# A change to a kernel

A Trainium2 kernel in raw Bass. Each change is traced through the code before it is run; then its result is given, and at the end why.

## The inputs

From the reference program:

~~~python
D_MODEL = 1024
BATCH = 1
SEQ = 1024
DEPTH = 1
DEC_BATCH = 8
DEC_SEQ = 1
PAST_LEN = 8192
PAGE_SIZE = 128
D_MIX = D_MODEL
D_HGRN = D_MIX // 2
D_S5 = D_MIX - D_HGRN
HGRN_HEAD_DIM = 128
HGRN_HEADS = D_HGRN // HGRN_HEAD_DIM
HGRN_CHUNK = 64
S5_GROUP_CH = 16
S5_GROUPS = D_S5 // S5_GROUP_CH
S5_STATE = 64
D_FF = ((8 * D_MODEL // 3 + 127) // 128) * 128
CONV_W = 3
D_IN_PROJ = 4 * D_HGRN + D_S5
ALPHA = (2 * DEPTH) ** 0.25
BETA = (8 * DEPTH) ** -0.25
LN_EPS = 1e-5
RMS_EPS = 1e-6
F_FLOOR = 1e-20
kernel_name = "hymba_hgrn2_s5_convffn_deepnorm_step"
~~~

The reference program's inputs, by name, type and shape:

~~~text
x_prompt: float32 [1, 1024, 1024]
x_sample: float32 [8, 1, 1024]
state_hgrn: float32 [1, 8, 4, 128, 128]
state_s5_re: float32 [1, 8, 32, 64]
state_s5_im: float32 [1, 8, 32, 64]
cache_ffn_conv: float32 [1, 8, 2, 5632]
w_in: float32 [1, 1024, 2560]
hgrn_lb_logits: float32 [1, 512]
hgrn_norm_g: float32 [1, 128]
s5_lambda_re: float32 [1, 32, 64]
s5_lambda_im: float32 [1, 32, 64]
s5_log_dt: float32 [1, 32]
s5_b_re: float32 [1, 32, 64, 16]
s5_b_im: float32 [1, 32, 64, 16]
s5_c_re: float32 [1, 32, 16, 64]
s5_c_im: float32 [1, 32, 16, 64]
s5_d: float32 [1, 512]
w_glu: float32 [1, 512, 512]
w_out: float32 [1, 1024, 1024]
ln1_g: float32 [1, 1024]
ln1_b: float32 [1, 1024]
w_ffn_up: float32 [1, 1024, 5632]
ffn_conv_w: float32 [1, 3, 5632]
ffn_conv_b: float32 [1, 5632]
w_ffn_down: float32 [1, 2816, 1024]
ln2_g: float32 [1, 1024]
ln2_b: float32 [1, 1024]
~~~

## The kernel

This version passes the check below. Parts that the changes do not touch are left out, as marked.

~~~python
import concourse.bass as bass
from concourse import mybir
from contextlib import ExitStack
F32 = mybir.dt.float32
F32R = mybir.dt.float32r
ALU = mybir.AluOpType
ACT = mybir.ActivationFunctionType
P = 128
D = 1024
KD = D // P
TP = 1024
NS = 8
T = TP + NS
NB = 3
CW = T // NB
# ... lines 16 to 18 left out
FF = 2816
JT = FF // P
G = 32
GC = G // HEADS
PR = GC // 2
SS = 64
L = 8
NL = TP // L
UC = NS + NL + NS
HC = NS + 1 + NL
ALPHA = 2.0 ** 0.25
# ... lines 30 to 37 stand in the diff
INV_TWO_PI = 0.15915494309189535
ROUND = 12582912.0
PI_SAFE = 3.1415925
U_N, F_N, GLU_N, OUT_N, FFN_N = 0, 4, 16, 20, 22
# ... lines 42 to 44 left out
HELD = 2 * NB
ACT_LEVEL = 6
LAST_BANKS = [3 * m + b for m, b in LAST[:HELD]]
# ... lines 48 to 53 left out
DIRECT = (14, 15)
# ... lines 55 to 83 left out
        last = len(rows_of(n)) - 1
# ... lines 85 to 108 left out
        elif step in ("a+", "b+"):
# ... lines 110 to 114 left out
        elif step in ("kt", "kv", "o"):
            o.append((step, h - 1))
        elif step in ("f0", "f1", "f2"):
# ... lines 118 to 153 left out
        elif step in ("zh", "zl"):
# ... lines 155 to 179 left out
        for step, slot in zip(S5_STEPS, S5_SLOTS[c]):
# ... lines 181 to 235 left out
        elif s[0] in parts:
# ... lines 237 to 241 left out
    return i % 6 if i else 6 + AHEAD_BANK
# ... lines 243 to 256 stand in the diff
        out += [("up", j0), ("down", q)] + [("up", j) for j in range(j0 + 1, j0 + nk)]
    return out + [("last", len(PARTS) - 1)]
STAGES = stages()
def weights_of(stage):
    kind, j = stage
    if kind == "up":
        return [("tile", j, s) for s in range(2)] if j < PLAIN else [("combo", j, x) for x in PREPARED]
    return [(kind, j, m) for m in range(KD)]
JOBS = [w for st in STAGES[1:] for w in weights_of(st)]
HI_COUNT = {w: i + 1 for i, w in enumerate(JOBS)}
LO_COUNT = {w: i + 1 for kinds in (("combo",), ("tile", "down", "last")) for i, w in enumerate(w for w in JOBS if w[0] in kinds)}
SUM_COUNT = {("combo", j, x): len(SUMS) * (j - PLAIN) + i + 1 for j in range(PLAIN, JT) for i, x in enumerate(SUMS)}
def group_count(j, name):
    return len(GROUPS) * (j - PLAIN) + [g for g, _ in GROUPS].index(name) + 1
def piece_count(j, name):
    return len(PIECES) * (j - PLAIN) + PIECES.index(name) + 1
def mix_count(j, name):
    return len(MIXES) * (j - PLAIN) + MIXES.index(name) + 1
def part_of(j):
    return max(q for q, (j0, _) in enumerate(PARTS) if j0 <= j)
# ... lines 277 to 286 left out
LOAD = load_numbers()
def slots_of(w):
    kind, j, x = w
    if kind == "combo":
        return [COMBOS.index(x)]
    if kind == "tile":
        return [4 * j + 2 * x, 4 * j + 2 * x + 1]
    return [2 * (x % 4), 2 * (x % 4) + 1]
def slot_users():
    before, user = {}, {}
# ... lines 297 to 305 left out
class Lane:
    def __init__(self, eng, own):
        self.eng, self.own, self.count, self.last = eng, own, {}, None
    def __call__(self, ins, event=None, by=1):
# ... lines 310 to 313 left out
        sem = self.own if event is None else event
        ins.then_inc(sem, by)
        key = id(sem)
        self.count[key] = self.count.get(key, 0) + by
        self.last = (sem, self.count[key])
# ... lines 319 to 323 left out
def layer(nc, xT, w_units, w_v, w_glu, w_out, w_up, w_dn, s5q, s5p, dskip, lbl, normg, lnp, convp, s0, cache_old,
          yT, hp, s5st, cache_new, hs, cache_row0):
    ctx = ExitStack()
    with ctx:
        def sb(name, shape, dt=F32, c=ctx):
            return c.enter_context(nc.sbuf_tensor(name, shape, dt))
        def sem(name):
            return ctx.enter_context(nc.semaphore(name))
        XH, XL = sb("XH", [P, KD, T], F32R), sb("XL", [P, KD, T], F32R)
        raw = [sb(f"raw{i}", [P, KD * P]) for i in range(2)]
        wh = [sb(f"wh{i}", [P, KD * P], F32R) for i in range(2)]
        p0 = ExitStack()
        WS = [sb(f"WS{i}", [P, KD * P], F32, p0) for i in range(2)]
# ... lines 337 to 344 left out
        psum = ctx.enter_context(nc.psum_tensor("psum", [P, 8, 512], F32))
# ... lines 346 to 357 left out
        E = sb("E", [P, 2, PR, NL], F32, pa)
# ... lines 359 to 380 left out
        FZ, Q, SG, K, QP, DP, SC = ([even[x], odd[x]] for x in ("FZ", "Q", "SG", "K", "QP", "DP", "SC"))
# ... lines 382 to 394 left out
        TR = sb("TR", [P, KD, T], F32R, p2)
        p2.close()
        R = sb("R", [P, KD, T])
# ... lines 398 to 401 left out
        WOL = [sb(f"WOL{m}", [P, KD * P], F32R, p2) for m in range(2, KD)]
# ... lines 403 to 409 stand in the diff
        p2.close()
# ... lines 411 to 417 stand in the diff
        yscr = nc.dram_tensor("yscr", [HEADS, P, GC * (NS + NL)], F32).ap()
# ... lines 419 to 421 left out
        def sems(names):
            return (sem(x) for x in names.split())
        def two(name):
            return [sem(f"{name}{i}") for i in range(2)]
# ... lines 426 to 450 left out
        acc1, mean1, xc1, sq1, sq1_low, sq_high = sems("acc1 mean1 xc1 sq1 sq1_low sq_high")
# ... lines 452 to 455 left out
        cp_in, cache_out = two("cp_in"), two("cache_out")
        halo, u_full, h0_ready, conv_done, silu_done = sems("halo u_full h0_ready conv_done silu_done")
        a_ready, a_hi, a_lo, row0_out = sems("a_ready a_hi a_lo row0_out")
# ... lines 459 to 465 stand in the diff
        block = ctx.enter_context(nc.Block())
        def banks(slot):
            return psum[:, 3 * slot:3 * slot + 3, 0:CW]
# ... lines 469 to 485 left out
        def blk(b):
            return slice(CW * b, CW * b + CW)
# ... lines 488 to 493 left out
        def half(buf, slot):
            return buf[slot // 2][:, HW * (slot % 2):HW * (slot % 2) + HW]
        def raw_half(x):
            i = int(x[2]) - 1
            return raw[int(x[1]) - 1][:, HW * i:HW * i + HW]
        def in_raw(n):
            return loaded[n % 2], 16 * (n // 2 + 1)
        def used(w):
            kind, j, x = w
            if kind == "combo":
                return group_done, group_count(j, [g for g, c in GROUPS if c == x][-1])
            if kind == "tile":
# ... lines 506 to 533 stand in the diff
            if n < OUT_N:
# ... lines 535 to 539 left out
        def _(sp):
# ... lines 541 to 548 left out
            def store_unit(n):
                sp.wait_ge(*evacuated(n))
                dst = uscr[n] if n < F_N else fscr[n - F_N]
# ... lines 552 to 682 left out
            def weights_in(w):
# ... lines 684 to 686 left out
                if kind == "up":
                    src, width = w_up[2 * j + x], KD * P
                else:
                    j0, nk = PARTS[j]
                    src, width = w_dn[x, :, j0 * P:(j0 + nk) * P], nk * P
# ... lines 692 to 696 left out
            def store_cache(j):
                for s in range(2):
                    sp.wait_ge(*full(j, s))
                    sp.dma_start(cache_new[2 * j + s], ub[s][:, TP:2 + T]).then_inc(cache_out[s], 16)
            def residual_in(q, m):
                if q == 0:
# ... lines 703 to 717 stand in the diff
                sp.dma_start(rscr[m], staged(m)).then_inc(rs_out[STAGE[m]], 16)
# ... lines 719 to 724 left out
            for b0, b1 in ((0, 2), (2, NB)):
                sp.wait_ge(x1_hi, KD * b1)
                for m in range(KD):
                    sp.dma_start(rscr[m][:, CW * b0:CW * b1], R[:, m, CW * b0:CW * b1]).then_inc(r_saved[b0 // 2], 16)
            for (kind, j), before, nxt in zip(STAGES[1:], STAGES, STAGES[2:] + [None]):
                if kind == "up":
                    weights_in((nxt[0], nxt[1], 0))
                    conv_params(j, 0)
                    if before[0] == "up":
                        store_cache(j - 1)
                    weights_in((nxt[0], nxt[1], 1))
# ... lines 736 to 766 stand in the diff
                    for m in range(KD):
                        sp.wait_ge(*stored_down(j - 1, m))
                    sp.wait_ge(group_done, group_count(JT - 1, GROUPS[-1][0]))
                    for m in range(KD):
                        if m >= 4:
                            weights_in(("last", j, m))
                        sp.dma_start(R[:, m, :], rscr[m]).then_inc(row_in[m], 16)
# ... lines 774 to 786 left out
        def _(act):
# ... lines 788 to 965 left out
            def hi(w):
                kind, j, x = w
                for u in BEFORE[w]:
                    if u == ("tile", 0, 0) or u == ("tile", 0, 1):
                        act.wait_ge(mm_done, FFN_N + u[2] + 1)
                    else:
                        act.wait_ge(*used(u))
                if kind == "combo" and x[0] == "A":
                    act.wait_ge(*in_raw(LOAD["up", j, int(x[1]) - 1]))
                    dst, src = half(wh, COMBOS.index(x)), raw_half(x)
                elif kind == "combo":
                    act.wait_ge(w_sum, SUM_COUNT[w])
                    i = COMBOS.index(x)
                    dst, src = half(wh, i), half(WS, i)
                elif kind == "tile":
                    act.wait_ge(*in_raw(LOAD["up", j, x]))
                    dst, src = wh[2 * j + x][:, :], raw[x][:, :]
                else:
                    act.wait_ge(*in_raw(LOAD[w]))
                    n = PARTS[j][1] * P
                    dst, src = wh[x % 4][:, 0:n], raw[x % 2][:, 0:n]
                act.activation(dst, src, ACT.Copy).then_inc(w_hi, 1)
# ... lines 988 to 1015 left out
            def evacuate_tile(j, s):
# ... lines 1017 to 1026 left out
                act.activation(b3(ub[s][:, 2:2 + T]), banks(s), ACT.Copy).then_inc(u_full, 1)
                act.activation(b3(hb[s][:, :]), banks(s), ACT.Identity, scale=cp[s][:, 2:3], bias=cp[s][:, 3:4]).then_inc(h_full[s], 1)
# ... lines 1029 to 1040 stand in the diff
                act.activation(hb[1][:, :], hb[1][:, :], ACT.Silu).then_inc(silu_done, 1)
            def gated_hi(j):
                q = part_of(j)
# ... lines 1044 to 1054 stand in the diff
                evacuate_tile(0, s)
            for (kind, j), before, nxt in zip(STAGES[1:], STAGES, STAGES[2:] + [None]):
# ... lines 1057 to 1114 stand in the diff
                        act.wait_ge(*stored_down(before[1], 7))
                    tap(j, 1)
                elif kind == "down":
                    silu(before[1])
                    for m in range(4, KD):
                        hi(("down", j, m))
                    for w in todo:
# ... lines 1122 to 1127 stand in the diff
                            gated_hi(JT - 1)
                        act.wait_ge(*in_raw(LOAD["last", j, m]))
                        n = PARTS[j][1] * P
                        act.activation(XH[:, m, 0:n], raw[m % 2][:, 0:n], ACT.Copy).then_inc(w_hi, 1)
            exp_and_ln()
            for s in range(2):
                act.wait_ge(cache_out[s], 16 * JT)
# ... lines 1135 to 1261 left out
        def _(pe):
# ... lines 1263 to 1508 left out
            def three(bank, w, k, xh, xl, start, stop, go_on=False):
                w_h, w_l = w
                for p_, (a, x) in enumerate(((w_h, xh), (w_h, xl), (w_l, xh))):
                    ins = nc.tensor.matmul(psum[:, bank, 0:CW], a[:, k * P:(k + 1) * P], x, start=(start and p_ == 0), stop=(stop and p_ == 2),
                                           skip_group_check=go_on)
                return ins
            def plain_pair(j):
                for s in range(2):
                    pe.wait_ge(*low_done(("tile", j, s)))
                    pe.wait_ge(h_full[s], j)
                    w = wh[2 * j + s], wl[2 * j + s]
                    for k in range(KD):
                        for b in range(NB):
# ... lines 1522 to 1577 stand in the diff
                for m in range(KD):
# ... lines 1579 to 1588 stand in the diff
                        for b in range(NB):
                            last = three(3 * (m % 2) + b, (wh[m % 4], wl[m % 4]), k, AH[:, k, blk(b)], AL[:, k, blk(b)], k == 0, k == nk - 1)
# ... lines 1591 to 1599 left out
            def group(i, ks):
                m, b = LAST[i]
                bank = LAST_BANKS[i % HELD]
# ... lines 1603 to 1610 stand in the diff
            def mean(b):
# ... lines 1612 to 1616 left out
                nc.tensor.matmul(psum[:, 6, 0:CW], ones_ln[:, :], R[:, KD - 1, blk(b)], start=False, stop=True).then_inc(mean2, 1)
            def variance(b):
# ... lines 1619 to 1623 left out
                nc.tensor.matmul(psum[:, 7, 0:CW], ones_ln[:, :], sqacc[:, 1, :], start=False, stop=True).then_inc(var2, 1)
            for i in range(HELD):
                m, b = LAST[i]
# ... lines 1627 to 1641 stand in the diff
                    pe.wait_ge(*low_done(("last", q, m)))
                pe.wait_ge(last_evac, i - HELD + 1)
# ... lines 1644 to 1660 left out
        def _(dve):
# ... lines 1662 to 2027 left out
            def scale_x1(b):
                def low(m):
                    dve.wait_ge(x1_hi, KD * b + m + 1)
                    me(TT(XL[:, m, blk(b)], R[:, m, blk(b)], XH[:, m, blk(b)].bitcast(F32), ALU.subtract), x1_lo)
# ... lines 2032 to 2058 left out
            scale_x1(NB - 1)
            me(dve.memset(ub[0][:, 0:2], 0.0))
# ... lines 2061 to 2079 stand in the diff
                for u in BEFORE["combo", j, x]:
                    if u == ("tile", 0, 0) or u == ("tile", 0, 1):
                        dve.wait_ge(mm_done, FFN_N + u[2] + 1)
                    else:
                        dve.wait_ge(*used(u))
                dst = half(WS, slot)
                s2, s3 = half(WS, COMBOS.index("S2")), half(WS, COMBOS.index("S3"))
                if x == "S3":
                    for s in range(2):
                        dve.wait_ge(*in_raw(LOAD["up", j, s]))
                    a, b_, op = raw_half("A11"), raw_half("A21"), ALU.subtract
                elif x == "S2":
                    dve.wait_ge(w_sum, SUM_COUNT["combo", j, "S3"])
                    a, b_, op = raw_half("A22"), s3, ALU.subtract
                elif x == "S1":
                    a, b_, op = raw_half("A21"), raw_half("A22"), ALU.add
                else:
                    dve.wait_ge(w_sum, SUM_COUNT["combo", j, "S2"])
                    a, b_, op = raw_half("A12"), s2, ALU.subtract
                TT(dst, a, b_, op).then_inc(w_sum, 1)
            def low_up(j, x):
                dve.wait_ge(w_hi, HI_COUNT["combo", j, x])
                i = COMBOS.index(x)
                src = raw_half(x) if x[0] == "A" else half(WS, i)
                TT(half(wl, i), src, half(wh, i).bitcast(F32), ALU.subtract).then_inc(c_lo, 1)
# ... lines 2105 to 2111 stand in the diff
                dve.wait_ge(cp_in[s], 16 * (j + 1))
                h_, u_, w = hb[s], ub[s], cp[s]
                STT(h_[:, 0:TP], u_[:, 1:1 + TP], w[:, 1:2], h_[:, 0:TP], ALU.mult, ALU.add)
                STT(h_[:, TP:T], w[:, 12:20], w[:, 1:2], h_[:, TP:T], ALU.mult, ALU.add).then_inc(h0_ready, 1)
                dve.wait_ge(h0_ready, 2 * j + s + 1)
                STT(h_[:, 0:TP], u_[:, 0:TP], w[:, 0:1], h_[:, 0:TP], ALU.mult, ALU.add)
# ... lines 2118 to 2188 stand in the diff
                    for m in range(KD):
                        dve.wait_ge(down_done, KD * j + m + 1)
                        dve.wait_ge(stage_in[STAGE[m]], 16 * (staged_before(j, m) + 2))
# ... lines 2192 to 2195 left out
                            TT(r, r, banks(m % 2), ALU.add).then_inc(down_evac, 1)
                        if m == 0:
# ... lines 2198 to 2213 stand in the diff
            def center(b):
# ... lines 2215 to 2262 left out
    up = [t + JT * s for t in range(JT) for s in range(2)]
# ... lines 2264 to 2296 left out
    down = [2 * t + s for s in range(2) for t in range(JT)]
    rows = cn[down].reshape(2 * FF, 2 + NS).T
# ... lines 2299 to 2303 left out
~~~

## The check

Each version is built for the chip and then run in the instruction-level simulator with its race detector on. The run must end, and the outputs must be finite and agree with the reference within bounds. A version can fail by a data race, a semaphore race, a deadlock, NaN or inf, wrong values, a read of memory that it has not written, or a refusal by the build. The simulator fills memory that was never written with NaN and refuses most reads of bytes that still belong to an earlier tile. The race detector takes semaphore waits and drains, with what follows from them, as order. Queue order serves between TensorE's matmuls and transposes, except in the row-tile case below; on another engine it does not order a compute instruction's write after an earlier compute instruction's read, whatever the distance. It also counts as data races, when nothing orders them, two engines on one PSUM bank and 32-partition quadrant, reads included; two matmuls from different row tiles of one tiling mode into one bank and quadrant; and two Pool instructions in which different Q7 cores both read or both write the same 16 partitions, the cores being counted from each operand's start partition. A wait on an engine's compute instruction covers its earlier compute instructions. Most reads of SBUF or PSUM bytes last written under another tensor's name are refused, padding included.

## Change 1, to the kernel above

~~~diff
--- before.py
+++ after.py
@@ -30,8 +30,9 @@
 LN_EPS = 1e-5
 RMS_EPS = 1e-6
 F_FLOOR = 1e-20
-PARTS = [(0, 4), (4, 4), (8, 4), (12, 5), (17, 5)]
-NK = max(n for _, n in PARTS)
+PARTS = [(0, 4), (4, 4), (8, 4), (12, 4), (16, 6)]
+NK = max(n for _, n in PARTS[:-1])
+QW = T // 4
 TWO_PI_1 = 6.28125
 TWO_PI_2 = 0.0019350051879882812
 TWO_PI_3 = 3.019916050e-07
@@ -243,14 +244,16 @@
 KH = KD // 2
 HW = KH * P
 PLAIN = 2
-COMBOS = ("A11", "A12", "S2", "S3", "S1", "A21", "S4", "A22")
-PREPARED = ("A11", "A12", "S3", "S1", "A21", "S2", "S4", "A22")
+COMBOS = ("A11", "S3", "S2", "S1", "A12", "S4", "A22")
+PREPARED = COMBOS
 SUMS = ("S3", "S2", "S1", "S4")
-GROUPS = [("P1", "A11"), ("P2", "A12"), ("E0", "A11"), ("P6", "S2"), ("E1", "A12"), ("P7", "S3"),
-          ("P5", "S1"), ("F0", "A21"), ("F1", "A22"), ("P3", "S4"), ("P4", "A22")]
-PIECES = ("P1", "U2", "E", "U4", "F", "C12")
-STAGE = (0, 1, 2, 3, 4, 0, 1, 4)
-MIXES = ("C11", "C22", "C21")
+GROUPS = [("P10", "A11"), ("P11", "A11"), ("P70", "S3"), ("P60", "S2"), ("P61", "S2"), ("P71", "S3"), ("P50", "S1"),
+          ("P51", "S1"), ("P20", "A12"), ("P21", "A12"), ("P30", "S4"), ("P31", "S4"), ("P40", "A22"), ("P41", "A22")]
+PIECES = ("P10", "P11", "U20", "U21", "U40", "U41", "C120", "C121")
+T_SUMS = ("T10", "T30", "T20", "T40", "T11", "T31", "T21", "T41")
+T_PARTS = ("T30", "T20", "T21", "T31", "T10", "T11", "T40", "T41")
+STAGE = (0, 1, 2, 3, 0, 1, 2, 3)
+MIXES = ("C220", "C221", "C110", "C111", "C210", "C211")
 def stages():
     out = [("up", j) for j in range(PARTS[0][1])]
     for q, (j0, nk) in enumerate(PARTS[1:]):
@@ -403,7 +406,9 @@
         WOH = [sb(f"WOH{m}", [P, KD * P], F32R, p2) for m in range(2, KD)]
         p2.close()
         AH, AL = sb("AH", [P, NK, T], F32R), sb("AL", [P, NK, T], F32R)
-        RS = [sb(f"RS{i}", [P, T]) for i in range(2)]
+        TH = sb("TH", [P, 4, KH, QW], F32R)
+        RS = sb("RS", [P, T])
+        sqacc = RS[:, 0:2 * CW].rearrange("p (i n) -> p i n", i=2)
         wh += [sb(f"wh{i}", [P, KD * P], F32R) for i in range(2, 4)]
         p2 = ExitStack()
         WS += [sb(f"WS{i}", [P, KD * P], F32, p2) for i in range(2, 4)]
@@ -411,7 +416,6 @@
         wl += [sb(f"wl{i}", [P, KD * P], F32R) for i in range(2, 4)]
         ub = [sb(f"ub{i}", [P, 2 + T]) for i in range(2)]
         hb = [sb(f"hb{i}", [P, T]) for i in range(2)]
-        sqacc = sb("sqacc", [P, NB - 1, CW])
         cp = [sb(f"cp{i}", [P, 20]) for i in range(2)]
         uscr = nc.dram_tensor("uscr", [HEADS, P, T], F32).ap()
         fscr = nc.dram_tensor("fscr", [3 * HEADS, P, T], F32).ap()
@@ -459,7 +463,7 @@
         w_hi, c_lo, w_lo, w_sum = sems("w_hi c_lo w_lo w_sum")
         tile_done, group_done, down_done, piece, mix = sems("tile_done group_done down_done piece mix")
         h_full = two("h_full")
-        rs_out = [sem(f"rs_out{i}") for i in range(5)]
+        rs_out = [sem(f"rs_out{i}") for i in range(4)]
         down_evac = sem("down_evac")
         r_saved = two("r_saved")
         t_sum, t_hi, t_lo = sems("t_sum t_hi t_lo")
@@ -506,28 +510,42 @@
                 return tile_done, 2 * (j - 1) + x + 1
             return down_done, KD * j + x + 1
         def staged(m):
-            return (RS[0][:, :], RS[1][:, :], ub[0][:, 2:2 + T], ub[1][:, 2:2 + T], hb[1][:, :])[STAGE[m]]
+            return (RS[:, :], ub[0][:, 2:2 + T], ub[1][:, 2:2 + T], hb[1][:, :])[STAGE[m]]
         def staged_before(q, m):
-            return q if m in (2, 3) else 2 * q + m // 5
+            return 2 * q + m // 4
         def stored_down(q, m):
             return rs_out[STAGE[m]], 16 * (staged_before(q, m) + 1)
         def full(j, s):
             if j < PLAIN:
                 return u_full, 2 * j + s + 1
-            return piece, piece_count(j, "EF"[s])
+            return (mix, mix_count(j, "C221")) if s else (piece, piece_count(j, "C121"))
         def low_done(w):
             return (c_lo if w[0] == "combo" else w_lo), LO_COUNT[w]
-        def ubb(s, b):
-            return ub[s][:, 2 + CW * b:2 + CW * b + CW]
+        def quarter(b):
+            return slice(QW * b, QW * b + QW)
+        def ubq(s, b):
+            return ub[s][:, 2 + QW * b:2 + QW * b + QW]
         def rows(buf, k0, b):
-            return buf[:, k0:k0 + KH, blk(b)]
-        T_SRC = {"T1": (0, 0), "T2": (KH, 1), "T4": (KH, 0), "T3": (0, 1)}
+            return buf[:, k0:k0 + KH, quarter(b)]
+        def t_place(x):
+            k0, b = {"T1": (0, 0), "T2": (KH, 1), "T4": (KH, 0), "T3": (0, 1)}[x[:2]]
+            return k0, 2 * int(x[2]) + b
         def t_sums(x):
-            return rows(R, *T_SRC[x])
+            return rows(R, *t_place(x))
         def t_low(x):
-            return rows(TR, *T_SRC[x])
+            return rows(TR, *t_place(x))
         def t_high(x):
-            return {"T1": rows(TR, 0, 2), "T2": rows(TR, KH, 2), "T3": rows(XH, 0, 1), "T4": rows(XL, 0, 1)}[x]
+            p = int(x[2])
+            if x[:2] in ("T3", "T2"):
+                return TH[:, 2 * p + ("T3", "T2").index(x[:2]), :, :]
+            return rows({"T1": XH, "T4": XL}[x[:2]], 0, 2 * p + 1)
+        def gated(buf, k):
+            if k < NK:
+                return {"H": AH, "L": AL}[buf][:, k, :]
+            return {"H": XH, "L": XL}[buf][:, k - NK, :]
+        held_row = JT - 2
+        def a_row(j):
+            return RS[:, :] if j == held_row else hb[0][:, :]
         def static_source(n):
             if n < GLU_N:
                 return w_units[n], KD * P
@@ -703,15 +721,15 @@
                     for i in range(2):
                         sp.wait_ge(r_saved[i], 16 * KD)
                 else:
-                    sp.wait_ge(*stored_down(q - 1, (5, 6, 2, 3, 7, 5, 6, 7)[m]))
+                    sp.wait_ge(*stored_down(q - 1, 4 + m % 4))
                 j = PARTS[q + 1][0]
-                if m in (2, 3):
+                if m in (1, 2):
                     sp.wait_ge(conv_done, 2 * j + 2)
-                    sp.wait_ge(cache_out[m - 2], 16 * (j + 1))
-                elif m == 4:
+                    sp.wait_ge(cache_out[m - 1], 16 * (j + 1))
+                elif m == 3:
                     sp.wait_ge(a_ready, j + 1)
-                elif m > 4:
-                    sp.wait_ge(*stored_down(q, (0, 1, 4)[m - 5]))
+                elif m > 3:
+                    sp.wait_ge(*stored_down(q, m - 4))
                 sp.dma_start(staged(m), rscr[m]).then_inc(stage_in[STAGE[m]], 16)
             def residual_out(q, m):
                 sp.wait_ge(down_evac, KD * q + m + 1)
@@ -736,31 +754,30 @@
                     conv_params(j, 1)
                     if nxt[0] == "down":
                         residual_in(nxt[1], 0)
-                        residual_in(nxt[1], 1)
                         weights_in(("down", nxt[1], 2))
                         weights_in(("down", nxt[1], 3))
                 elif kind == "down":
                     weights_in(("down", j, 4))
                     store_cache(before[1])
+                    residual_in(j, 1)
                     residual_in(j, 2)
-                    residual_in(j, 3)
                     weights_in(("down", j, 5))
                     residual_out(j, 0)
+                    residual_in(j, 3)
                     weights_in(("down", j, 6))
+                    residual_out(j, 1)
                     residual_in(j, 4)
-                    residual_out(j, 1)
                     weights_in(("down", j, 7))
+                    residual_out(j, 2)
                     residual_in(j, 5)
-                    residual_out(j, 2)
                     weights_in(("up", nxt[1], 0))
+                    residual_out(j, 3)
                     residual_in(j, 6)
-                    residual_out(j, 3)
                     weights_in(("up", nxt[1], 1))
                     residual_out(j, 4)
-                    residual_out(j, 5)
                     residual_in(j, 7)
-                    residual_out(j, 6)
-                    residual_out(j, 7)
+                    for m in range(5, KD):
+                        residual_out(j, m)
                 else:
                     weights_in(("last", j, 2))
                     weights_in(("last", j, 3))
@@ -1029,12 +1046,16 @@
             def take(j, name, group, s, b, bank):
                 act.wait_ge(group_done, group_count(j, group))
                 act.wait_ge(conv_done, 2 * (j - 1) + s + 1)
-                act.activation(ubb(s, b), psum[:, bank, 0:CW], ACT.Copy).then_inc(piece, 1)
+                act.activation(ubq(s, b), psum[:, bank, 0:QW], ACT.Copy).then_inc(piece, 1)
             def tap(j, s):
                 act.wait_ge(cp_in[s], 16 * (j + 1))
-                act.wait_ge(a_lo, j)
-                act.wait_ge(piece, piece_count(j, ("C12", "F")[s]))
-                act.wait_ge(mix, mix_count(j, ("C11", "C21")[s]))
+                if s == 0 and j - 1 == held_row:
+                    act.wait_ge(a_ready, j)
+                elif s == 0:
+                    act.wait_ge(a_lo, j)
+                if s == 0:
+                    act.wait_ge(piece, piece_count(j, "C121"))
+                act.wait_ge(mix, mix_count(j, ("C111", "C211")[s]))
                 act.activation(hb[s][:, :], ub[s][:, 2:2 + T], ACT.Identity, scale=cp[s][:, 2:3], bias=cp[s][:, 3:4]).then_inc(h_full[s], 1)
             def silu(j):
                 act.wait_ge(conv_done, 2 * j + 2)
@@ -1044,11 +1065,10 @@
                 act.wait_ge(a_ready, j + 1)
                 if q:
                     act.wait_ge(down_done, KD * q)
-                act.activation(AH[:, j - PARTS[q][0], :], hb[0][:, :], ACT.Copy).then_inc(a_hi, 1)
+                act.activation(gated("H", j - PARTS[q][0]), a_row(j), ACT.Copy).then_inc(a_hi, 1)
             def high(x):
-                act.wait_ge(t_sum, 4)
-                act.wait_ge(r_saved[1], 16 * KD)
-                if x in ("T3", "T4"):
+                act.wait_ge(t_sum, T_SUMS.index(x) + 1)
+                if x[:2] in ("T1", "T4"):
                     act.wait_ge(tile_done, 2 * (PLAIN - 1))
                 act.activation(t_high(x), t_sums(x), ACT.Copy).then_inc(t_hi, 1)
             for s in range(2):
@@ -1057,58 +1077,67 @@
                 todo = weights_of(nxt) if nxt else []
                 if kind == "up" and j < PLAIN:
                     silu(j - 1)
-                    high("T1")
+                    high("T30")
                     gated_hi(j - 1)
-                    high("T2")
-                    for w in todo[:2]:
+                    for x in T_PARTS[1:4]:
+                        high(x)
+                    for w in todo[:4]:
                         hi(w)
                     evacuate_tile(j, 0)
-                    for w in todo[2:6]:
+                    for w in todo[4:6]:
                         hi(w)
                     evacuate_tile(j, 1)
                     for w in todo[6:]:
                         hi(w)
                 elif kind == "up":
-                    bank = 6 + (j - PLAIN) % 2
-                    if before[0] == "down":
-                        act.wait_ge(*stored_down(before[1], 2))
-                    take(j, "P1", "P1", 0, 0, bank)
+                    after = before[0] == "down"
+                    if after:
+                        act.wait_ge(*stored_down(before[1], 5))
+                    take(j, "P10", "P10", 0, 0, 6)
                     if j == PLAIN:
-                        high("T3")
-                    after = before[0] == "down"
+                        high("T10")
+                    take(j, "P11", "P11", 0, 2, 7)
+                    if j == PLAIN:
+                        high("T11")
                     if nxt[0] == "up" and not after:
                         hi(todo[0])
+                    if after:
+                        act.wait_ge(*stored_down(before[1], 6))
+                    take(j, "U20", "P60", 1, 0, 6)
                     if not after:
                         silu(j - 1)
-                    else:
-                        act.wait_ge(*stored_down(before[1], 3))
-                    take(j, "U2", "P6", 1, 0, bank)
-                    gated_hi(j - 1)
-                    act.wait_ge(cache_out[0], 16 * j)
-                    take(j, "E", "E1", 0, 2, 4)
+                    take(j, "U21", "P61", 1, 2, 7)
+                    if j - 1 != held_row:
+                        gated_hi(j - 1)
+                    if nxt[0] == "up" and after:
+                        hi(todo[0])
                     if j == PLAIN:
-                        high("T4")
-                    early = 2 if j == PLAIN else 3
+                        high("T40")
+                        high("T41")
                     if nxt[0] == "up":
-                        for w in todo[int(not after):early]:
-                            hi(w)
+                        hi(todo[1])
+                        take(j, "U40", "P50", 1, 1, 6)
+                        act.wait_ge(cache_out[1], 16 * j)
+                        hi(todo[2])
+                        take(j, "U41", "P51", 1, 3, 7)
+                        hi(todo[3])
+                        hi(todo[4])
                     else:
                         hi(todo[0])
-                    take(j, "U4", "P5", 1, 1, bank)
+                        take(j, "U40", "P50", 1, 1, 6)
+                        act.wait_ge(cache_out[1], 16 * j)
+                        take(j, "U41", "P51", 1, 3, 7)
+                        hi(todo[1])
+                    take(j, "C120", "P30", 0, 1, 6)
+                    act.wait_ge(cache_out[0], 16 * j)
+                    take(j, "C121", "P31", 0, 3, 7)
                     if nxt[0] == "up":
-                        for w in todo[early:6]:
-                            hi(w)
-                    else:
-                        hi(todo[1])
-                    act.wait_ge(cache_out[1], 16 * j)
-                    take(j, "F", "F1", 1, 2, 5)
-                    if nxt[0] == "down":
+                        hi(todo[5])
+                    elif nxt[0] == "down":
                         hi(todo[2])
-                    take(j, "C12", "P3", 0, 1, bank)
                     tap(j, 0)
                     if nxt[0] == "up":
                         hi(todo[6])
-                        hi(todo[7])
                     elif nxt[0] == "down":
                         hi(todo[3])
                     if after:
@@ -1122,6 +1151,7 @@
                         hi(w)
                 else:
                     act.wait_ge(group_done, group_count(JT - 1, GROUPS[-1][0]))
+                    gated_hi(held_row)
                     for m in range(2, KD):
                         if m == 4:
                             silu(JT - 1)
@@ -1522,56 +1552,61 @@
                             last = three(3 * s + b, w, k, XH[:, k, blk(b)], XL[:, k, blk(b)], k == 0, k == KD - 1)
                     last.then_inc(tile_done, 1)
             def sources(name, k):
-                if name in ("P4", "P5", "P6", "P7"):
-                    x = {"P4": "T4", "P5": "T1", "P6": "T2", "P7": "T3"}[name]
+                p = int(name[2])
+                if name[:2] in ("P4", "P5", "P6", "P7"):
+                    x = {"P4": "T4", "P5": "T1", "P6": "T2", "P7": "T3"}[name[:2]] + name[2]
                     return t_high(x)[:, k, :], t_low(x)[:, k, :]
-                k0, b = {"P1": (0, 0), "P2": (KH, 0), "P3": (KH, 1), "E0": (0, 2), "E1": (KH, 2), "F0": (0, 2), "F1": (KH, 2)}[name]
-                return XH[:, k0 + k, blk(b)], XL[:, k0 + k, blk(b)]
+                k0, b = {"P1": (0, 0), "P2": (KH, 0), "P3": (KH, 1)}[name[:2]]
+                return XH[:, k0 + k, quarter(2 * p + b)], XL[:, k0 + k, quarter(2 * p + b)]
+            def quarters(bank, w, k, xh, xl, start, stop, go_on):
+                w_h, w_l = w
+                for p_, (a, x) in enumerate(((w_h, xh), (w_h, xl), (w_l, xh))):
+                    ins = nc.tensor.matmul(psum[:, bank, 0:QW], a[:, k * P:(k + 1) * P], x, start=(start and p_ == 0), stop=(stop and p_ == 2),
+                                           skip_group_check=go_on)
+                return ins
             def up_pair(j, before):
                 e = j - PLAIN
-                acc = 6 + e % 2
                 for name, combo in GROUPS:
                     pe.wait_ge(*low_done(("combo", j, combo)))
-                    if name == "P1":
-                        if e >= 2:
-                            pe.wait_ge(piece, piece_count(j - 2, "C12"))
+                    product_of, p = name[:2], int(name[2])
+                    if product_of == "P1":
+                        if e:
+                            pe.wait_ge(piece, piece_count(j - 1, f"C12{p}"))
+                        elif p == 0:
+                            pe.wait_ge(xc1, KD * NB)
                         else:
-                            pe.wait_ge(xc1, KD * NB)
                             pe.wait_ge(rstd1, NB)
-                    elif name == "P2":
+                    elif product_of == "P2":
                         if before[0] == "down":
                             pe.wait_ge(down_evac, KD * (before[1] + 1) - 1)
                         elif e:
-                            pe.wait_ge(mix, mix_count(j - 1, "C11"))
+                            pe.wait_ge(mix, mix_count(j - 1, f"C11{p}"))
                         else:
                             pe.wait_ge(h_full[0], PLAIN)
-                    elif name == "E0":
+                    elif product_of == "P7":
                         if before[0] == "down":
                             pe.wait_ge(down_evac, KD * (before[1] + 1))
                         elif e:
-                            pe.wait_ge(piece, piece_count(j - 1, "E"))
+                            pe.wait_ge(mix, mix_count(j - 1, f"C21{p}"))
                         else:
                             pe.wait_ge(h_full[1], PLAIN)
-                    elif name == "P6":
-                        pe.wait_ge(piece, piece_count(j, "P1"))
-                    elif name == "P7" and e:
-                        pe.wait_ge(mix, mix_count(j - 1, "C21"))
-                    elif name == "P5":
-                        pe.wait_ge(piece, piece_count(j, "U2"))
-                    elif name == "F0" and e:
-                        pe.wait_ge(piece, piece_count(j - 1, "F"))
-                    elif name == "P3":
-                        pe.wait_ge(piece, piece_count(j, "U4"))
-                    elif name == "P4":
-                        pe.wait_ge(mix, mix_count(j, "C22"))
-                    if e == 0 and name in ("P4", "P5", "P6", "P7"):
-                        pe.wait_ge(t_lo, {"P5": 1, "P6": 2, "P7": 3, "P4": 4}[name])
-                    bank = {"P1": acc, "P6": acc, "P5": acc, "P3": acc, "P2": 0, "P7": 3, "P4": 3, "E0": 4, "E1": 4, "F0": 5, "F1": 5}[name]
+                    elif product_of == "P6":
+                        pe.wait_ge(piece, piece_count(j, f"P1{p}"))
+                    elif product_of == "P5":
+                        pe.wait_ge(piece, piece_count(j, f"U2{p}"))
+                    elif product_of == "P3":
+                        pe.wait_ge(piece, piece_count(j, f"U4{p}"))
+                    else:
+                        pe.wait_ge(mix, mix_count(j, f"C22{p}"))
+                    if e == 0 and product_of in ("P4", "P5", "P6", "P7"):
+                        x = {"P4": "T4", "P5": "T1", "P6": "T2", "P7": "T3"}[product_of] + name[2]
+                        pe.wait_ge(t_lo, T_PARTS.index(x) + 1)
+                    bank = {"P1": 6, "P6": 6, "P5": 6, "P3": 6, "P2": 0, "P7": 3, "P4": 3}[product_of] + p
                     i = COMBOS.index(combo)
                     w = half(wh, i), half(wl, i)
-                    new, end = name not in ("P6", "P5", "P3", "P4", "E1", "F1"), name not in ("E0", "F0")
+                    go_on = product_of in ("P6", "P5", "P3", "P4")
                     for k in range(KH):
-                        last = three(bank, w, k, *sources(name, k), new and k == 0, end and k == KH - 1, name in ("P6", "P5", "P3", "P4"))
+                        last = quarters(bank, w, k, *sources(name, k), not go_on and k == 0, k == KH - 1, go_on)
                     last.then_inc(group_done, 1)
             def down(q, before):
                 j0, nk = PARTS[q]
@@ -1579,10 +1614,9 @@
                     pe.wait_ge(*low_done(("down", q, m)))
                     if m == 0:
                         pe.wait_ge(a_lo, j0 + nk)
-                        pe.wait_ge(mix, mix_count(before[1], "C11"))
+                        pe.wait_ge(mix, mix_count(before[1], "C111"))
                     elif m == 1:
-                        pe.wait_ge(mix, mix_count(before[1], "C21"))
-                        pe.wait_ge(piece, piece_count(before[1], "F"))
+                        pe.wait_ge(mix, mix_count(before[1], "C211"))
                     else:
                         pe.wait_ge(down_evac, KD * q + m - 1)
                     for k in range(nk):
@@ -1603,8 +1637,8 @@
                 for k in ks:
                     r = slice(k * P, (k + 1) * P)
                     w_h, w_l = (wh[m][:, r], wl[m][:, r]) if m < 2 else (XH[:, m, r], XL[:, m, r])
-                    for p_, (w, x) in enumerate(((w_h, AH), (w_h, AL), (w_l, AH))):
-                        last = nc.tensor.matmul(psum[:, bank, 0:CW], w, x[:, k, blk(b)],
+                    for p_, (w, x) in enumerate(((w_h, "H"), (w_h, "L"), (w_l, "H"))):
+                        last = nc.tensor.matmul(psum[:, bank, 0:CW], w, gated(x, k)[:, blk(b)],
                                                 start=(k == 0 and p_ == 0), stop=(k == nk - 1 and p_ == 2))
                 if k == nk - 1:
                     last.then_inc(last_done, 1)
@@ -1627,15 +1661,15 @@
                 if b == 0:
                     pe.wait_ge(*low_done(("last", q, m)))
                 if i == 0:
-                    pe.wait_ge(a_lo, j0 + nk - 1)
-                    pe.wait_ge(mix, mix_count(JT - 1, "C11"))
+                    pe.wait_ge(a_lo, held_row)
+                    pe.wait_ge(mix, mix_count(JT - 1, "C111"))
                 if i == NB:
-                    pe.wait_ge(mix, mix_count(JT - 1, "C21"))
-                    pe.wait_ge(piece, piece_count(JT - 1, "F"))
-                group(i, range(nk - 1))
-            pe.wait_ge(a_lo, JT)
-            for i in range(HELD):
-                group(i, [nk - 1])
+                    pe.wait_ge(mix, mix_count(JT - 1, "C211"))
+                group(i, range(NK))
+            for k in range(NK, nk):
+                pe.wait_ge(a_lo, j0 + k + 1)
+                for i in range(HELD):
+                    group(i, [k])
             for i in range(HELD, len(LAST)):
                 m, b = LAST[i]
                 if b == 0:
@@ -2061,19 +2095,19 @@
             me(dve.memset(ub[1][:, 0:2], 0.0), halo)
             def combine(dst, a, b_, op):
                 dve.tensor_tensor(dst, a, b_, op).then_inc(t_sum, 1)
-            def low(x, count):
-                dve.wait_ge(t_hi, count)
+            def low(x):
+                dve.wait_ge(t_hi, T_PARTS.index(x) + 1)
                 dve.tensor_tensor(t_low(x), t_sums(x), t_high(x).bitcast(F32), ALU.subtract).then_inc(t_lo, 1)
-            def combine_rows(part):
-                b11, b12, b21, b22 = rows(R, 0, 0), rows(R, 0, 1), rows(R, KH, 0), rows(R, KH, 1)
+            def combine_rows(p, part):
+                b11, b12, b21, b22 = rows(R, 0, 2 * p), rows(R, 0, 2 * p + 1), rows(R, KH, 2 * p), rows(R, KH, 2 * p + 1)
                 if part == 0:
-                    dve.wait_ge(r_saved[0], 16 * KD)
+                    dve.wait_ge(r_saved[p], 16 * KD)
                     combine(b11, b12, b11, ALU.subtract)
                     combine(b12, b22, b12, ALU.subtract)
                     return
-                dve.wait_ge(t_sum, 1)
+                dve.wait_ge(t_sum, 4 * p + 1)
                 combine(b22, b22, b11, ALU.subtract)
-                dve.wait_ge(t_sum, 3)
+                dve.wait_ge(t_sum, 4 * p + 3)
                 combine(b21, b21, b22, ALU.subtract)
             def add_up(j, x):
                 slot = COMBOS.index(x)
@@ -2105,7 +2139,7 @@
             def gated_lo(j):
                 dve.wait_ge(a_hi, j + 1)
                 k = j - PARTS[part_of(j)][0]
-                TT(AL[:, k, :], hb[0][:, :], AH[:, k, :].bitcast(F32), ALU.subtract).then_inc(a_lo, 1)
+                TT(gated("L", k), a_row(j), gated("H", k).bitcast(F32), ALU.subtract).then_inc(a_lo, 1)
             def conv(j, s):
                 dve.wait_ge(h_full[s], j + 1)
                 dve.wait_ge(*full(j, s))
@@ -2118,71 +2152,87 @@
                 STT(h_[:, TP:T], w[:, 4:12], w[:, 0:1], h_[:, TP:T], ALU.mult, ALU.add).then_inc(conv_done, 1)
             def gate(j):
                 dve.wait_ge(silu_done, j + 1)
-                TT(hb[0][:, :], hb[0][:, :], hb[1][:, :], ALU.mult).then_inc(a_ready, 1)
-            def c11(j):
-                dve.wait_ge(group_done, group_count(j, "P2"))
-                dve.wait_ge(piece, piece_count(j, "P1"))
-                TT(ubb(0, 0), ubb(0, 0), psum[:, 0, 0:CW], ALU.add).then_inc(mix, 1)
-            def c22(j):
-                dve.wait_ge(group_done, group_count(j, "P7"))
-                dve.wait_ge(piece, piece_count(j, "U4"))
-                TT(ubb(1, 1), ubb(1, 1), psum[:, 3, 0:CW], ALU.add).then_inc(mix, 1)
-            def c21(j):
-                dve.wait_ge(group_done, group_count(j, "P4"))
-                dve.wait_ge(piece, piece_count(j, "U2"))
-                TT(ubb(1, 0), ubb(1, 0), psum[:, 3, 0:CW], ALU.add).then_inc(mix, 1)
-            combine_rows(0)
+                if j == held_row:
+                    dve.wait_ge(*stored_down(len(PARTS) - 2, 4))
+                TT(a_row(j), hb[0][:, :], hb[1][:, :], ALU.mult).then_inc(a_ready, 1)
+            def c11(j, p):
+                dve.wait_ge(group_done, group_count(j, f"P2{p}"))
+                dve.wait_ge(piece, piece_count(j, f"P1{p}"))
+                TT(ubq(0, 2 * p), ubq(0, 2 * p), psum[:, p, 0:QW], ALU.add).then_inc(mix, 1)
+            def c22(j, p):
+                dve.wait_ge(group_done, group_count(j, f"P7{p}"))
+                dve.wait_ge(piece, piece_count(j, f"U4{p}"))
+                TT(ubq(1, 2 * p + 1), ubq(1, 2 * p + 1), psum[:, 3 + p, 0:QW], ALU.add).then_inc(mix, 1)
+            def c21(j, p):
+                dve.wait_ge(group_done, group_count(j, f"P4{p}"))
+                dve.wait_ge(piece, piece_count(j, f"U2{p}"))
+                TT(ubq(1, 2 * p), ubq(1, 2 * p), psum[:, 3 + p, 0:QW], ALU.add).then_inc(mix, 1)
+            combine_rows(0, 0)
             conv(0, 0)
             for (kind, j), before, nxt in zip(STAGES[1:], STAGES, STAGES[2:] + [None]):
                 k = nxt[1] if nxt and nxt[0] == "up" else None
                 if kind == "up" and j < PLAIN:
                     conv(j - 1, 1)
-                    combine_rows(1)
+                    combine_rows(0, 1)
                     gate(j - 1)
-                    low("T1", 1)
+                    low("T30")
                     gated_lo(j - 1)
-                    low("T2", 2)
+                    low("T20")
+                    combine_rows(1, 0)
+                    combine_rows(1, 1)
                     low_up(k, "A11")
-                    low_up(k, "A12")
                     add_up(k, "S3")
+                    low("T21")
+                    low("T31")
                     add_up(k, "S2")
+                    low_up(k, "S3")
+                    low_up(k, "S2")
                     conv(j, 0)
-                    low_up(k, "S3")
                     add_up(k, "S1")
                     low_up(k, "S1")
-                    low_up(k, "A21")
+                    low_up(k, "A12")
                     add_up(k, "S4")
-                    for x in PREPARED[5:]:
-                        low_up(k, x)
+                    low_up(k, "S4")
+                    low_up(k, "A22")
                 elif kind == "up":
                     if before[0] == "up":
                         conv(j - 1, 1)
+                        if j == PLAIN:
+                            low("T10")
+                            low("T11")
+                        if k:
+                            low_up(k, "A11")
+                        gate(j - 1)
+                    if j - 1 != held_row:
+                        gated_lo(j - 1)
+                    if k:
+                        if before[0] == "down":
+                            low_up(k, "A11")
+                        add_up(k, "S3")
+                        add_up(k, "S2")
                     if j == PLAIN:
-                        low("T3", 3)
-                    c11(j)
-                    if k and before[0] == "up":
-                        low_up(k, "A11")
-                    if before[0] == "up":
-                        gate(j - 1)
-                    gated_lo(j - 1)
-                    if k and before[0] == "down":
-                        low_up(k, "A11")
-                    if j == PLAIN:
-                        low("T4", 4)
+                        low("T40")
+                        low("T41")
+                    c22(j, 0)
+                    if k:
+                        low_up(k, "S3")
+                    c22(j, 1)
+                    if k:
+                        add_up(k, "S1")
+                        low_up(k, "S2")
+                    c11(j, 0)
+                    if k:
+                        low_up(k, "S1")
+                    c11(j, 1)
                     if k:
                         low_up(k, "A12")
-                        for x in SUMS[:3]:
-                            add_up(k, x)
-                    c22(j)
+                        add_up(k, "S4")
+                    c21(j, 0)
                     if k:
-                        for x in PREPARED[2:5]:
-                            low_up(k, x)
-                        add_up(k, "S4")
-                        low_up(k, "S2")
-                    c21(j)
+                        low_up(k, "S4")
+                    c21(j, 1)
                     conv(j, 0)
                     if k:
-                        low_up(k, "S4")
                         low_up(k, "A22")
                 elif kind == "down":
                     conv(before[1], 1)
@@ -2198,16 +2248,18 @@
                             gate(before[1])
                         elif m == 5:
                             low_up(k, "A11")
+                            add_up(k, "S3")
                         elif m == 6:
-                            low_up(k, "A12")
-                            for x in SUMS[:2]:
-                                add_up(k, x)
+                            add_up(k, "S2")
+                            low_up(k, "S3")
+                            add_up(k, "S1")
+                            low_up(k, "S2")
                         elif m == 7:
-                            add_up(k, "S1")
                             add_up(k, "S4")
-                            for x in PREPARED[2:]:
+                            for x in ("S1", "A12", "S4", "A22"):
                                 low_up(k, x)
                 else:
+                    gated_lo(held_row)
                     conv(JT - 1, 1)
                     gate(JT - 1)
                     gated_lo(JT - 1)
~~~

### Trace

1. Diff hunks in order.
- Constants: PARTS ends (16, 6), NK = 4, QW = 1032/4 = 258; COMBOS falls from 8 slots to 7; GROUPS, PIECES, MIXES are per quarter pair; STAGE uses 4 buffers.
- Buffers: TH is new, RS is one tensor, sqacc becomes a view of RS, `rs_out` has 4 semaphores.
- Helpers: `full`, `quarter`, `t_place`, `t_high`, `gated`, `a_row` (row 20 sits in RS).
- SP: residual staging order. ACT: `take`, `tap`, `high`, stage order. PE: `sources`, `quarters`, `up_pair`, `down`, last groups. DVE: `combine_rows(p, part)`, `low`, c11/c22/c21, stage order.

2. Strassen sums. `combine_rows` emits T1p, T3p, T2p, T4p, giving t_sum 1..4 for p=0 and 5..8 for p=1, which is T_SUMS. The reads of T1p and T2p wait 4p+1 and 4p+3. r_saved[0] covers columns 0–687 and quarters 0–1 end at 515; p=1 waits r_saved[1] after r_saved[0]. High order T30, T20, T21, T31, T10, T11, T40, T41 equals T_PARTS, as does the low order. Counts hold.

3. TR is allocated in p2, `p2.close()` follows, then R of the same shape, so `low` apparently subtracts in place over R. Is T40's read of R's b22 finished before `low("T20")` writes it? `high("T20")` waits only t_sum 3. However `gated_lo(0)` comes first and waits a_hi, whose ACT copy waited a_ready from `gate(0)`, a later DVE instruction than T40. Covered.

4. The same question for T41 (t_sum 8) and `low("T21")`: `high("T21")` waits 7, and A11 and S3 in between show no wait on T41. Against this, `low("T21")` itself reads exactly those bytes before replacing them, the form of `combine(b12, b22, b12)` directly after `combine(b11, b12, b11)`, which ran clean with no wait. The printed rule on a write after an earlier read would still count it. A possible race remains, softened by that example.

5. PSUM. P1/P6/P5/P3 use bank 6+p, P2 uses p, P7/P4 use 3+p. P60 waits P10's piece, P50 waits U20, P30 waits U40, next P10 waits C120. P40 waits C220, and the next pair's P70 waits C210. Each output is 258 fp32, inside one bank of 512. ACT's order P10, P11, U20, U21, U40, U41, C120, C121 matches PIECES; DVE's order c22, c11, c21 matches MIXES. After a down stage, P70 waits all eight evacuations, P20 seven (m=6 is the last user of banks 0–2). These accesses are ordered, which is what the Trainium skill's PSUM page asks for by bank.

6. ub reuse. The cache store reads ub columns 1024..1033; quarter 3 spans 776..1033. U41 waits cache_out[1] and C121 waits cache_out[0]; C221 follows U41. `full` names C121 and C221, the final writes to those columns. `tap` adds C111 and C211 before conv reads the rest. Staging waits 5, 6, 7 precede P10, U20 and `tap(j, 1)`. No gap.

7. Row 20. `gate(20)` writes RS after stored_down(3, 4) = 128 on rs_out[0]: eight stores (two per down, four downs). `tap(21, 0)` waits a_ready 21, so hb[0] is free. `gated_hi(20)` writes XH row 0 after the final group_done, and XL row 0 follows a_hi 21. Last weights occupy XH/XL rows 2..7, 6·128 = 768 columns. PE waits a_lo 20, then 21, then 22. T1 and T4 high parts go to rows 0–3, quarters 1 and 3, which P1, P2, P3 never read. Closed.

8. Weight combos. Slots: A11 0, S3 1, S2 2, S1 3, A12 4, S4 5, A22 6. `add_up("S4")` still falls in the else branch: `a, b_, op = raw_half("A12"), s2, ALU.subtract`, with `s2 = half(WS, COMBOS.index("S2"))`, i.e. WS1, columns 0–511. It must find S2 intact. `low_up` writes `half(wl, i)` from `half(WS, i)`.

9. Does wl share WS's bytes? For indices 2 and 3 it is printed: `WS += [... p2)`, `p2.close()`, `wl += [...]`, with equal shapes. WS0 and WS1 stand in their own stack p0, whose close is among lines left out. Space decides. Old bytes per partition: XH and XL 66048, raw 8192, wh 16384, wl 16384, R 33024, AH and AL 41280, RS 8256, sqacc 2752, ub 8272, hb 8256, cp 160: 209008. A separate WS0/WS1 adds 8192, making 217200, above 224 − 16 KiB = 212992 as the Trainium skill's SBUF page counts it. The passing kernel therefore needs WS0/WS1 overlaid, and wl0/wl1, same shape, is the in-place partner.

10. Old DVE order agrees: each branch ran `add_up` S4 before `low_up` S2, and S2's sum before S3's low. The new order keeps the second rule only. With j = 1, k = 2: add S3, add S2, low S3, low S2, conv, add S1, low S1, low A12, add S4. Steady `up` has `low_up(k, "S2")` before `c11(j, 0)` and S4 after `c11(j, 1)`. Down has low S2 at m=6, S4 at m=7. So `low_up(2, "S2")` writes wl1's first half, then `add_up(2, "S4")` reads WS1 there: bytes last written under wl1. That read is refused; were it allowed, S4 would be A12 minus only the low residue of S2, spoiling P3 and C12.

11. Is the order fixed? Both are on DVE's in-order queue, and add S4 waits only for S2's w_sum, long past. Every schedule meets it, at the first combo pair.

12. Space of the new version: TH +16512, AH/AL −8256, RS −4128, sqacc −2752, net +1376, giving 210384 plus left-out constants; the total cannot be formed, about 2,400 bytes remain for them.

13. Ranking: the certain fault, given the overlay forced by space, is the read of WS1's S2 after wl1 overwrote it. The T21/T41 write after read is only possible, and space cannot be settled. The forecast is a refused read of another tensor's bytes.

Verdict before the run: it reads memory that it has not written, or goes out of bounds (chance of passing: 17 in 100).

### Result

The version deadlocked.

~~~text
DeadlockException: Deadlock detected!
simulate(): machine quiescent with 18 timeline(s) still parked — deadlock:
  core 0 I-14303: parked on SemWait { wait: SyncWait { sync_type: semaphore, id: 242, ant_name: Some("h_full0"), wait_mode: sem_ge_imm, wait_value: Some(2), wait_reg: None }, receive_overhead_ns: 11 }
  core 0 I-1770: parked on SemWait { wait: SyncWait { sync_type: semaphore, id: 236, ant_name: Some("w_sum"), wait_mode: sem_ge_imm, wait_value: Some(3), wait_reg: None }, receive_overhead_ns: 8 }
  core 0 I-3425: parked on SemWait { wait: SyncWait { sync_type: semaphore, id: 233, ant_name: Some("w_hi"), wait_mode: sem_ge_imm, wait_value: Some(24), wait_reg: None }, receive_overhead_ns: 35 }
[cut]
~~~

## Trying a fix

Printed waits, of 18, the rest cut: `h_full0` 2 fits `conv(1, 0)`; `w_sum` 3 is S1's sum for pair 2, awaited by `hi`; `w_hi` 24 is 2 + 3·7 + 1, down weight (0, 0), which stands downstream. In stage up 1, `for w in todo[:4]:` puts `hi` of S1 before `evacuate_tile(1, 0)`. DVE adds S1 only after `conv(1, 0)`, which needs that evacuation: a cycle. S1 must move behind the evacuation; this keeps DVE's order there. Step 10's fault is likely behind it: if wl1 overlays WS1, `low_up` of S2 destroys the sum that `add_up` of S4 reads, in all three stage kinds. S2's low must follow S4's sum, and `LO_COUNT`, taken from PREPARED, must follow the new low order.

~~~diff
--- before.py
+++ after.py
@@ -248,4 +248,5 @@
 PREPARED = COMBOS
 SUMS = ("S3", "S2", "S1", "S4")
+LOWERED = ("A11", "S3", "S1", "A12", "S2", "S4", "A22")
 GROUPS = [("P10", "A11"), ("P11", "A11"), ("P70", "S3"), ("P60", "S2"), ("P61", "S2"), ("P71", "S3"), ("P50", "S1"),
           ("P51", "S1"), ("P20", "A12"), ("P21", "A12"), ("P30", "S4"), ("P31", "S4"), ("P40", "A22"), ("P41", "A22")]
@@ -269,4 +270,5 @@
 HI_COUNT = {w: i + 1 for i, w in enumerate(JOBS)}
 LO_COUNT = {w: i + 1 for kinds in (("combo",), ("tile", "down", "last")) for i, w in enumerate(w for w in JOBS if w[0] in kinds)}
+LO_COUNT.update({("combo", j, x): len(LOWERED) * (j - PLAIN) + i + 1 for j in range(PLAIN, JT) for i, x in enumerate(LOWERED)})
 SUM_COUNT = {("combo", j, x): len(SUMS) * (j - PLAIN) + i + 1 for j in range(PLAIN, JT) for i, x in enumerate(SUMS)}
 def group_count(j, name):
@@ -1082,8 +1084,8 @@
                     for x in T_PARTS[1:4]:
                         high(x)
-                    for w in todo[:4]:
+                    for w in todo[:3]:
                         hi(w)
                     evacuate_tile(j, 0)
-                    for w in todo[4:6]:
+                    for w in todo[3:6]:
                         hi(w)
                     evacuate_tile(j, 1)
@@ -2187,5 +2189,4 @@
                     add_up(k, "S2")
                     low_up(k, "S3")
-                    low_up(k, "S2")
                     conv(j, 0)
                     add_up(k, "S1")
@@ -2193,4 +2194,5 @@
                     low_up(k, "A12")
                     add_up(k, "S4")
+                    low_up(k, "S2")
                     low_up(k, "S4")
                     low_up(k, "A22")
@@ -2220,5 +2222,4 @@
                     if k:
                         add_up(k, "S1")
-                        low_up(k, "S2")
                     c11(j, 0)
                     if k:
@@ -2228,4 +2229,5 @@
                         low_up(k, "A12")
                         add_up(k, "S4")
+                        low_up(k, "S2")
                     c21(j, 0)
                     if k:
@@ -2254,8 +2256,7 @@
                             low_up(k, "S3")
                             add_up(k, "S1")
-                            low_up(k, "S2")
                         elif m == 7:
                             add_up(k, "S4")
-                            for x in ("S1", "A12", "S4", "A22"):
+                            for x in ("S1", "A12", "S2", "S4", "A22"):
                                 low_up(k, x)
                 else:
~~~

S1's high part now follows the evacuation that releases `conv(1, 0)`, so the cycle opens. S2's low follows S4's sum in every stage, as in the passing kernel, and `LOWERED` matches the three DVE orders; ACT's `w_hi` order stays. Each S2 low still finds its high part issued earlier. Space is unchanged. The open risks are left-out waits on `c_lo` that assume the old order, and a race or wrong reuse in the quarter scheme that the deadlock hid. Chance of passing: 62 in 100.

The patched version passed the check.

The run confirms that the stage with j = 1 no longer parks and that the check finds no fault in the rest; the patched version was not run on a chip. Taking `todo[:3]` cures the cycle and gives up one `hi` ahead of the evacuation. Moving S2's `low_up` and adding `LOWERED` rests on an overlay of WS1 and wl1 in left-out lines. No run tested that part alone, so its need is not proven.

## Why change 1 failed

The rule comes from the code and from queue order: the Trainium skill's TensorE page calls ScalarE and VectorE strict FIFO, so an increment behind a parked wait does not come until that wait is met. `evacuate_tile(j, 0)` holds the increment of `h_full[0]` for this stage. Before change 1, ACT took only `todo[:2]` (A11 and A12, which need no sum) ahead of it. A chip would hang too, since no schedule breaks the cycle (not run).

The trace in hindsight. Step 10 wrote down "add S2, low S3, low S2, conv, add S1" without opening `conv`'s first wait, and step 11 said that "Every schedule meets it". Both assumed that DVE gets past `conv(j, 0)`. No step visited ACT's new `for w in todo[:4]` beside `PREPARED = COMBOS`; step 1 named it only as "stage order". Step 11 also said that add S4 "waits only for S2's w_sum", passing over the `BEFORE` waits in `add_up`. Step 13 then ranked the S4 read as "the certain fault", although that read rests on the inferred overlay and was not reached in this run.

The S4 suspicion of steps 8 to 10 was never reached in the failing run, because `add_up(k, "S4")` stood behind that `conv`. It rests on an inferred overlay of WS1 and wl1. The patched version has S4's sum before S2's low in all three stage kinds, so its pass neither confirms nor refutes that the old order would have been refused.

Step 4's possible race at `low("T21")` did not show: the patch leaves T41 and `low("T21")` in their order with no wait added, and the check, race detector included, passed.

To carry over. When a change regroups work between two in-order engines, list for each moved job the wait it now puts ahead of an increment, and check that the partner's matching increment does not stand behind a wait that depends on that same increment, directly or through another engine, first trip included.
